# A change to a kernel

A Trainium2 kernel in raw Bass. Each change is traced through the code before it is run; then its result is given, and at the end why.

## The inputs

From the reference program:

~~~python
D_MODEL = 1024
BATCH = 1
SEQ = 256
DEPTH = 2
N_MIXERS = 2
N_MLSTM_LAYERS = (DEPTH + N_MIXERS - 1) // N_MIXERS
N_ATTN_LAYERS = DEPTH // N_MIXERS
MLSTM_HEADS = 4
MLSTM_QK_DIM = D_MODEL // (2 * MLSTM_HEADS)
MLSTM_V_DIM = D_MODEL // MLSTM_HEADS
MLSTM_CHUNK = 128
MLSTM_N_GATES = 4 * MLSTM_HEADS
MLSTM_IN_WIDTH = 2 * MLSTM_HEADS * MLSTM_QK_DIM + 2 * D_MODEL + MLSTM_N_GATES
FGATE_BIAS_LO = 3.0
FGATE_BIAS_HI = 6.0
ATTN_HEAD_DIM = 64
ATTN_Q_HEADS = D_MODEL // ATTN_HEAD_DIM
ATTN_KV_HEADS = 4
ATTN_GROUP = ATTN_Q_HEADS // ATTN_KV_HEADS
WINDOW = 128
ATTN_BLOCK = 128
ATTN_IN_WIDTH = (ATTN_Q_HEADS + 2 * ATTN_KV_HEADS) * ATTN_HEAD_DIM
ROPE_THETA = 10000.0
D_FF = -(-(8 * D_MODEL) // (3 * 256)) * 256
EPS = 1e-6
DEPTH_2 = 1
N_META = 16
BLOCK_Q = 128
RMS_EPS = 1e-6
MLA_HEADS = 16
MLA_Q_RANK = 256
MLA_KV_RANK = 128
MLA_NOPE_DIM = 64
MLA_ROPE_DIM = 32
MLA_V_DIM = 64
MLA_WIDTH = MLA_HEADS * MLA_V_DIM
FOX_HEADS = 16
FOX_HEAD_DIM = 64
def setup_inputs(seed=0):
    out = dict(first_inputs(seed))
    for name, value in second_inputs(seed + 1).items():
        if name != "x":
            out[name + "_2"] = value
    return out
def setup_inputs(seed=0):
    import zlib
    import numpy as np
    out = dict(_drawn_inputs(seed))
    spreads = {}
    factors = {'mlstm_norm_w': 3.129, 'attn_sink': 40.634, 'norm_ffn_w': 3.12}
    for name, (base, spread) in spreads.items():
        noise = np.random.default_rng([zlib.crc32(name.encode()), seed]).standard_normal(out[name].shape)
        drawn = base * np.exp(spread * noise) if base else spread * noise
        out[name] = __import__('jax').numpy.asarray(drawn.astype(out[name].dtype))
    for name, factor in factors.items():
        out[name] = (out[name] * factor).astype(out[name].dtype)
    return out
~~~

## The kernel

This version passes the check below. Parts that the changes do not touch are left out, as marked.

~~~python
from contextlib import ExitStack
import numpy as np
import concourse.bass as bass
from concourse import mybir
from concourse.alu_op_type import AluOpType as ALU
F32 = mybir.dt.float32
F32R = mybir.dt.float32r
I32 = mybir.dt.int32
ACT = mybir.ActivationFunctionType
AX = mybir.AxisListType.X
P = 128
R = 2
S = P * R
M = 16
L = M + S
D = 1024
KT = D // P
CH = 512
# ... lines 19 to 28 left out
C_AKV, C_AQ, C_AOUT = 19, 20, 22
C_C0, C_FK, C_FQ, C_FV, C_ZM, C_GA, C_BRM, C_ZF, C_GB, C_BRF, C_OUT = 35, 36, 38, 40, 42, 43, 46, 48, 49, 52, 54
# ... lines 31 to 81 left out
USE = acc_plan()
OUT_PARTS = ((0, slice(0, D)), (1, slice(0, CH)), (1, slice(CH, D)))
A_HALVES = {0: (C_AOUT, 0), 4: (C_AOUT, 1), 7: (C_AOUT + 1, 0)}
ST_TILES = {"x0": 8, "m_out": 8, "f0": 8, "x1": 8, "a_out": 8, "f1": 8, "u": 8, "cqkv": 3, "o_mla": 8, "o_fox": 8, "mixed": 8}
LAST = {("fk", 3): C_FK, ("fk", 7): C_FK + 1, ("fq", 3): C_FQ, ("fq", 7): C_FQ + 1}
for _name, _c in (("mv", C_MV), ("mout", C_MOUT), ("aout", C_AOUT), ("zm", C_ZM), ("brm", C_BRM),
                  ("ga", C_GA), ("zf", C_ZF), ("brf", C_BRF), ("gb", C_GB), ("out", C_OUT)):
    for _j in range(2):
        LAST[(_name, _j, 1)] = _c + _j * STRIDE.get(_name, 1)
for _j in range(2):
    LAST[("fv", _j, 2)] = C_FV + _j
del LAST[("brf", 1, 1)]
HALVES = {0: [(C_FK + 2, 0), (C_FK + 2, 1)]}
for _n, _keys in enumerate(RIDERS):
    if LAST.get(_keys[-1], N_CHUNKS) + 2 < N_CHUNKS and _n + 1 < 2 * NH:
        _c = LAST[_keys[-1]] + 2
        _at = _n + (len(_keys) == 2)
        HALVES.setdefault(_at, []).append((_c, 0))
        HALVES.setdefault(_at + (_c != C_FK + 3), []).append((_c, 1))
# ... lines 101 to 110 left out
def two_blocks(nc, w_main, w_side, params, rows, c_l0, c_l1, c_b2, ident_d, x_d, meta_d, pos_d, out_d):
    ctx = ExitStack()
    with ctx:
        def sb(name, shape, dt=F32):
            return ctx.enter_context(nc.sbuf_tensor(name, shape, dt))
        def sem(name):
            return ctx.enter_context(nc.semaphore(name))
        bank = [ctx.enter_context(nc.psum_tensor(f"bank{i}", [P, 512], F32)) for i in range(8)]
        acc, tp = bank[0:2], bank[2:4]
        sc_bank, as_bank = (bank[4], bank[3]), (bank[2], bank[3], bank[4], bank[6])
        def tp_bank(n):
            return bank[2] if ST["o_mla"] <= n < ST["o_fox"] + FOX_EARLY else tp[n % 2]
# ... lines 123 to 125 left out
        s_raw = sb("s_raw", [P, 2, D])
        s_hi = sb("s_hi", [P, 2, D], F32R)
        s_lo = sb("s_lo", [P, 2, D], F32R)
        h = sb("h", [P, R, D])
# ... lines 130 to 151 left out
        y_hi = s_hi[:, :, :].rearrange("p a b -> p (a b)").rearrange("p (k t) -> p k t", k=KT)
        y_lo = s_lo[:, :, :].rearrange("p a b -> p (a b)").rearrange("p (k t) -> p k t", k=KT)
# ... lines 154 to 157 left out
        XN = ar(4224, R, D)
        mqT, mkT, m_kn = ar(0, H0, S), ar(1024, H0, S), ar(2048, R, H0, DK)
        v_aug, o_gate = ar(6272, R, H0, VW), ar(8336, R, D)
# ... lines 161 to 176 left out
        cosT, sinT, a_o = ar(14720, S), ar(14976, S), ar(6272, R, D)
# ... lines 178 to 182 left out
        fkT, fqT, f_v, f_vm = ar(0, 8, L), ar(2176, 8, S), s_raw[:, :, :], ar(6272, D)
        kT, v_m, v_mm = ar(7296, NH, L), ar(11648, R, D), ar(13696, D)
        o_fox, y_mix = ar(7296, R, D), ar(9344, R, D)
# ... lines 186 to 188 left out
        meta_v = [v_mm[:, 0:CH], v_mm[:, CH:D], f_vm[:, 0:CH], f_vm[:, CH:D]]
# ... lines 190 to 193 left out
        out_sq = ar(11648, CH)
# ... lines 195 to 197 left out
        hm, um, m_tmp = ar(11904, D), ar(12928, D), ar(3328, KT, M)
        sq = ar(9840, D)
# ... lines 200 to 202 left out
        o_mla = XN
# ... lines 204 to 208 left out
        row_g = ar(6272, D)
        x_landed, w_first = [sem("x_landed0"), sem("x_landed1")], sem("w_first")
        q_hi_ok, q_lo_ok, r0_ok, r0_ps, gates_ps, mk_ps, mk_ok = (
            sem(n) for n in ("q_hi_ok", "q_lo_ok", "r0_ok", "r0_ps", "gates_ps", "mk_ps", "mk_ok"))
        w_landed = [sem("w_landed0"), sem("w_landed1")]
        w_hi_ok, w_lo_ok = sem("w_hi_ok"), sem("w_lo_ok")
        s_landed = [sem("s_landed0"), sem("s_landed1")]
        s_hi_ok, s_lo_ok, s_used = sem("s_hi_ok"), sem("s_lo_ok"), sem("s_used")
        acc_ready = [sem("acc_ready0"), sem("acc_ready1")]
        acc_free = [sem("acc_free0"), sem("acc_free1")]
        tp_ready, st_hi_ok, st_lo_ok = sem("tp_ready"), sem("st_hi_ok"), sem("st_lo_ok")
        xn_ready = sem("xn_ready")
        h_ready, h_half = sem("h_ready"), sem("h_half")
        av_ok = sem("av_ok")
        um_ok, um_ps, um_g, um_hi, um_lo, ru_ok, ru_ps, rrow_ok = (
            sem(n) for n in ("um_ok", "um_ps", "um_g", "um_hi", "um_lo", "ru_ok", "ru_ps", "rrow_ok"))
        hg_ok = sem("hg_ok")
        rs_ok, rb_ps = sem("rs_ok"), sem("rb_ps")
        ss_ok = sem("ss_ok")
        in_landed, meta_landed, c0_landed, c1_landed, c2_landed = (
            sem("in_landed"), sem("meta_landed"), sem("c0_landed"), sem("c1_landed"), sem("c2_landed"))
        pos_landed, rowg_landed = sem("pos_landed"), [sem("rowg_landed0"), sem("rowg_landed1")]
        silu_ok, g_tp, g_hi_ok, g_lo_ok = sem("silu_ok"), sem("g_tp"), sem("g_hi_ok"), sem("g_lo_ok")
        zero_ok = sem("zero_ok")
        out_landed = sem("out_landed")
# ... lines 234 to 236 left out
        gr_ok, fa_ok, fe_ok, rows_ok, hl_ok, mc_ps, mc_ok = (sem(n) for n in ("gr_ok", "fa_ok", "fe_ok", "rows_ok", "hl_ok", "mc_ps", "mc_ok"))
        kn_ps, kn_ok, bc_ps, t_ok, in_ps, ei_ok = (sem(n) for n in ("kn_ps", "kn_ok", "bc_ps", "t_ok", "in_ps", "ei_ok"))
        s0_ps, wt_ok, sd_ok, kw_ok, c_ps, c_ok, qi_ok = (sem(n) for n in ("s0_ps", "wt_ok", "sd_ok", "kw_ok", "c_ps", "c_ok", "qi_ok"))
        n_ps, rd_ok, hf_ok, n_done, hs_ok, va_ok = (sem(n) for n in ("n_ps", "rd_ok", "hf_ok", "n_done", "hs_ok", "va_ok"))
        og1_ok = sem("og1_ok")
        n_bank = (bank[6], bank[7], bank[4], bank[6])
        c_bank = (bank[5], bank[7])
        ang_ok, tab_ok, rot_ok, es_in, es_ok = (sem(n) for n in ("ang_ok", "tab_ok", "rot_ok", "es_in", "es_ok"))
        sc_ps, nm_ok, p_ok, pt_ps, pt_ok, ptm_ok, o_ps, o_ok = (
            sem(n) for n in ("sc_ps", "nm_ok", "p_ok", "pt_ps", "pt_ok", "ptm_ok", "o_ps", "o_ok"))
        k_ok, cum_ok = sem("k_ok"), sem("cum_ok")
        f_ps, f1_ok, f2_ok, ncum_ok, kpe_ps, kp_ok, kr_ps = (
            sem(n) for n in ("f_ps", "f1_ok", "f2_ok", "ncum_ok", "kpe_ps", "kp_ok", "kr_ps"))
# ... lines 250 to 256 stand in the diff
        @block.sync
        def _(sp):
            def main_half(c, g):
                dst = w_raw[:, g, :, :].rearrange("p k n -> p (k n)")
                sp.dma_start(dst, w_main[c, g]).then_inc(w_landed[g], 16)
            def main(c):
# ... lines 263 to 296 left out
            for c, units in ((C_FK, (U_K, U_V)), (C_FK + 1, (U_Q, U_Q + 1)), (C_FQ, (U_Q + 2,)), (C_FQ + 1, (U_Q + 3,))):
# ... lines 298 to 300 left out
            with sp.Fori(C_FV, N_CHUNKS) as c:
                main(c)
            out_rows = out_d.rearrange("(r p) d -> p r d", p=P)
            for i, (r, part) in enumerate(OUT_PARTS):
                sp.wait_ge(z_ok, Z_GATED + i + 1)
                sp.dma_start(out_rows[:, r, part], XN[:, r, part]).then_inc(out_landed, 16)
            sp.wait_ge(out_landed, 16 * len(OUT_PARTS))
        @block.gpsimd
        def _(pool):
# ... lines 310 to 319 left out
            for hh in range(H0):
# ... lines 321 to 335 left out
                n = USE[("mo", hh // 2, hh % 2)]
                pool.wait_ge(acc_free[n % 2], n // 2 + 1)
# ... lines 338 to 340 left out
            pool.dma_start(hm[0:M, :], meta_d).then_inc(meta_landed, 16)
            pool.dma_start(a_mask, c_l1.rearrange("p (r s) -> p r s", r=R)).then_inc(c1_landed, 16)
            pool.dma_start(pos_i[:, :], pos_d.to_broadcast([P, S])).then_inc(pos_landed, 16)
            pool.wait_ge(h_ready, 3)
            pool.dma_start(b2c, c_b2[:, 0:L + S]).then_inc(c2_landed, 16)
            pool.dma_start(b2k, c_b2[:, L + S:]).then_inc(c2_landed, 16)
# ... lines 347 to 357 stand in the diff
                pe.matmul(out, ah, bh, start=first, stop=False)
                pe.matmul(out, ah, bl, start=False, stop=False)
                return pe.matmul(out, al, bh, start=False, stop=last)
            def acc_wait(key):
                n = USE[key]
                if n >= 2:
                    pe.wait_ge(acc_free[n % 2], n // 2)
                return acc[n % 2]
            def done(ins, key):
                ins.then_inc(acc_ready[USE[key] % 2], 1)
            def tok_cols(t):
                return slice(0, P) if t == 2 else slice(M + t * P, M + (t + 1) * P)
            def part_a(c, key, t, k0, k1, sh=x_hi, sl=x_lo, n0=0, n1=CH, moved=0):
                bank_ = acc_wait(key) if k0 == 0 else acc[USE[key] % 2]
# ... lines 372 to 381 left out
            def part_meta(c, key, k0, k1):
                bank_ = acc_wait(key) if k0 == 0 else acc[USE[key] % 2]
# ... lines 384 to 391 left out
            def part_b(c, key, b, t0, k0=0, k1=KT):
                bank_ = acc_wait(key) if k0 == 0 else acc[USE[key] % 2]
# ... lines 394 to 400 left out
            def evacuated(*keys):
                for key in keys:
                    pe.wait_ge(acc_free[USE[key] % 2], USE[key] // 2 + 1)
# ... lines 404 to 432 left out
            def xn(r, k):
                return XN[:, r, k * P:(k + 1) * P]
# ... lines 435 to 440 left out
            def halves_tile(c, key, b0, k, to=None):
                bank_ = to
                if to is None:
                    bank_ = acc_wait(key) if k == 0 else acc[USE[key] % 2]
# ... lines 445 to 466 left out
            for k0 in (0, KT // 2):
                for i in range(2):
# ... lines 469 to 472 left out
                    elif i == 0:
                        pe.wait_ge(r0_ok, 1)
                        for r in range(R):
                            turned = pe.transpose(bank[4][:, r * P:(r + 1) * P], stat[:, 24 + r:25 + r].to_broadcast([P, P]), ident[:, :])
                        turned.then_inc(r0_ps, 1)
# ... lines 478 to 557 left out
            def m_out_tiles(k):
                for r in range(R):
                    part_a(C_MOUT, ("mout", 0, r), r, k, k + 1, sh=y_hi, sl=y_lo, moved=M)
# ... lines 561 to 569 left out
            mixer_rest("mout", C_MOUT, "f0", y_hi, y_lo)
            def ffn(layer, mixer, next_st):
                name, c0, u0 = f"ffn{layer}", C_FFN[layer], U_DOWN[layer]
                n0 = USE[(name, 0, 0)]
                def up(f, j, transposes):
                    slot = (c0 + j) % 2
                    for r in range(R):
                        b_ = (n0 + r) % 2
                        pe.wait_ge(acc_free[b_], (n0 + r) // 2 + f)
                        for k in range(KT):
# ... lines 580 to 584 left out
                            ins = mm3(acc[b_][:, :], x_hi[:, k, cols], x_lo[:, k, cols],
                                      w_hi[:, slot, k, :], w_lo[:, slot, k, :], k == 0, k == KT - 1)
                        ins.then_inc(acc_ready[b_], 1)
                def turn(f):
                    for r in range(R):
                        pe.wait_ge(acc_free[(n0 + r) % 2], (n0 + r) // 2 + f + 1)
# ... lines 591 to 628 left out
                def first(k, r):
# ... lines 630 to 632 left out
                    ins = mm3(acc[(n0 + r) % 2][:, :], x_hi[:, k, cols], x_lo[:, k, cols],
# ... lines 634 to 636 left out
                for r in range(R):
                    pe.wait_ge(acc_free[(n0 + r) % 2], (n0 + r) // 2)
# ... lines 639 to 662 left out
            def a_value_tiles(k):
                bank_ = acc_wait(("av",)) if k == 0 else acc[USE[("av",)] % 2]
# ... lines 665 to 716 left out
            def a_out_turn(k):
# ... lines 718 to 721 left out
                to_stationary("a_out", lambda r, k: a_o[:, r, k * P:(k + 1) * P], None, 0, ks=(k,))
            def a_out_tiles(k):
                st_wait("a_out", k)
                for r in range(R):
                    part_a(C_AOUT, ("aout", 0, r), r, k, k + 1, sh=y_hi, sl=y_lo, moved=M)
# ... lines 727 to 758 left out
            mixer_rest("aout", C_AOUT, "f1", y_hi, y_lo)
# ... lines 760 to 769 left out
            part_b(C_FK, ("fk", 0), 0, 0)
# ... lines 771 to 778 left out
            part_b(C_FK, ("fk", 1), 1, 0)
            pe.wait_ge(kp_ok, 1)
            pe.matmul(bank[6][:, 0:L], k_sum[0:64, :], kp[0:64, :], start=True, stop=True).then_inc(kr_ps, 1)
            part_b(C_FK, ("fk", 2), 2, 0)
# ... lines 783 to 786 left out
            part_b(C_FK, ("fk", 3), 3, 0, 0, KT // 2)
            cqkv_turn(2)
            part_b(C_FK, ("fk", 3), 3, 0, KT // 2, KT)
# ... lines 790 to 815 left out
            def mla_query(n):
                if n < 3:
                    b = acc_wait(("uq", n))
                else:
                    b = bank[2]
                    if n > 3:
                        pe.wait_ge(uq_ok, n - 3)
# ... lines 823 to 832 left out
                else:
                    ins.then_inc(uq_ps, 1)
# ... lines 835 to 870 left out
            def meta_turn(g):
                pe.wait_ge(mp_ok, GROUP * (g + 1))
                if g == 0:
                    pe.wait_ge(uq_ok, GROUP + 1)
                pe.wait_ge(st_lo_ok, (ST["o_mla"], ST["o_mla"] + 4, ST["o_mla"] + 8, ST["o_fox"] + FOX_EARLY)[g])
# ... lines 876 to 884 left out
            def spread(key):
                i = list(SPREADS.values()).index(key)
                pe.wait_ge(uq_ok, list(SPREADS)[i] + 1)
# ... lines 888 to 895 left out
            def rider(key, half):
                kind = key[0]
                if kind in ("fk", "fq"):
                    b = key[1]
                    c = (C_FK if kind == "fk" else C_FQ) + b // 4
                    part_b(c, key, b % 4, 0 if kind == "fk" else M)
                    return
                c = {"fv": C_FV, "zm": C_ZM, "brm": C_BRM, "ga": C_GA, "zf": C_ZF, "brf": C_BRF, "gb": C_GB,
                     "out": C_OUT}[kind] + key[1] * STRIDE.get(kind, 1)
                if kind == "fv" and key[2] == 0:
                    pe.wait_ge(xm_ok, 1)
                    part_meta(c, key, 4 * half, 4 * half + 4)
                    return
                t = key[2] - 1 if kind == "fv" else key[2]
                y = kind in ("brm", "brf")
                part_a(c, key, t, 4 * half, 4 * half + 4, sh=y_hi if y else x_hi, sl=y_lo if y else x_lo,
                       moved=M if y else 0)
            def riders(keys, half):
                if len(keys) == 2:
                    rider(keys[half], 0)
                elif keys:
                    rider(keys[0], half)
            def head_scores(n):
                if n < 3:
                    evacuated(("uq", n))
                else:
                    pe.wait_ge(uq_ok, n - 2)
# ... lines 923 to 933 left out
            def o_fox_turn(k):
                to_stationary("o_fox", lambda r, k: o_fox[:, r, k * P:(k + 1) * P], z_ok, 10, ks=(k,))
# ... lines 936 to 990 left out
            def o_fox_rows(r, k):
                return o_fox[:, r, k * P:(k + 1) * P]
            def mixed_rows(r, k):
                return y_mix[:, r, k * P:(k + 1) * P]
            y_tiles("o_fox", o_fox_rows, {FOX_EARLY: 12}, C_BRF, [("brf", 0, r) for r in range(R)], y_hi, y_lo, M, FOX_EARLY)
            for half in range(2):
                rider(("brf", 1, 0), half)
            to_stationary("mixed", mixed_rows, z_ok, 14, ks=range(2))
            for half in range(2):
                rider(("brf", 1, 1), half)
            y_tiles("mixed", mixed_rows, {4: 16}, C_OUT, [("out", 0, r) for r in range(R)], x_hi, x_lo, 0, 2)
            for r in range(R):
                for half in range(2):
                    rider(("out", 1, r), half)
        @block.scalar
        def _(act):
            def split_main(c, slot):
                for g in range(2):
                    act.wait_ge(w_landed[g], 16 * c + 16)
                    act.activation(w_hi[:, slot, 4 * g:4 * g + 4, :], w_raw[:, g, :, :], ACT.Copy).then_inc(w_hi_ok, 1)
            def split_side(u, after=None):
                act.wait_ge(s_landed[u % 2], 16 * (u // 2 + 1))
                if after is not None:
                    act.wait_ge(acc_ready[USE[after] % 2], USE[after] // 2 + 1)
                act.activation(s_hi[:, u % 2, :], s_raw[:, u % 2, :], ACT.Copy).then_inc(s_hi_ok, 1)
            def acc_in(key):
                n = USE[key]
                act.wait_ge(acc_ready[n % 2], n // 2 + 1)
                return acc[n % 2]
            def freed(ins, key):
                ins.then_inc(acc_free[USE[key] % 2], 1)
                if key in LAST and [key] not in RIDERS and LAST[key] + 2 < N_CHUNKS:
                    split_main(LAST[key] + 2, LAST[key] % 2)
            def carry(out, key, width=CH, scale=1.0, rows=P):
                b = acc_in(key)
                freed(act.activation(out, b[0:rows, 0:width], ACT.Copy, scale=scale), key)
            def meta_in(out, rest, key, width):
                b = acc_in(key)
                act.activation(rest[0:M, 0:width], b[2 * M:3 * M, 0:width], ACT.Copy)
                act.activation(out, b[0:M, 0:width], ACT.Copy).then_inc(acc_free[USE[key] % 2], 1)
# ... lines 1031 to 1039 left out
            def sums(name, src, after, value, scratch=XN):
                act.wait_ge(after, value)
                for r in range(R):
                    ins = act.activation(scratch[:, r, :], src[:, r, :], ACT.Square, accum_out=stat[:, r:r + 1])
                ins.then_inc(ss_ok, 1)
# ... lines 1045 to 1054 left out
            def split_half(c, slot, g):
                act.wait_ge(w_landed[g], 16 * c + 16)
                act.activation(w_hi[:, slot, 4 * g:4 * g + 4, :], w_raw[:, g, :, :], ACT.Copy).then_inc(w_hi_ok, 1)
            act.wait_ge(zero_ok, 1)
            act.activation(stat[:, 30:31], stat[:, 30:31], ACT.Square)
# ... lines 1060 to 1062 left out
            for k in range(KT):
# ... lines 1064 to 1071 left out
                if k in (2, 3):
                    r = k - 2
                    ins = act.activation(XN[:, r, :], h[:, r, :], ACT.Square, accum_out=stat[:, r:r + 1])
                    if r:
                        ins.then_inc(ss_ok, 1)
            split_side(0)
            split_half(1, 1, 0)
            split_half(1, 1, 1)
# ... lines 1080 to 1083 left out
            acc_in(("mq", 1))
# ... lines 1085 to 1092 left out
            for c in range(2):
                for r in range(R):
# ... lines 1095 to 1098 left out
                    else:
                        key = ("mv", c, r)
                        act.activation(v_aug[:, r, 2 * c:2 * c + 2, 0:DV], acc_in(key)[:, :], ACT.Copy,
                                       scale=stat[:, 24 + r:25 + r]).then_inc(acc_free[USE[key] % 2], 1)
# ... lines 1103 to 1105 left out
            def squares(hh):
                act.wait_ge(n_done, 2 * hh + 2)
                for r in range(R):
                    ins = act.activation(m_sq[:, 4 * r + hh, :], XN[:, r, hh * DV:(hh + 1) * DV], ACT.Square,
                                         accum_out=stat[:, 4 * (hh // 2) + 2 * r + hh % 2:4 * (hh // 2) + 2 * r + hh % 2 + 1])
                if hh % 2:
                    ins.then_inc(ss_ok, 1)
            def gate_in_0(hh):
                key = ("mo", hh // 2, hh % 2)
                b = acc_in(key)
                freed(act.activation(o_gate[:, hh % 2, hh // 2 * CH:(hh // 2 + 1) * CH], b[:, :], ACT.Tanh,
                                     scale=half_0[:, hh % 2:hh % 2 + 1]), key)
            m2_tile = lambda k: y_hi[:, k, :]
            for hh in range(H0):
# ... lines 1120 to 1131 left out
                split_half(C_MO + 1 + hh // 2, 1 - hh // 2, hh % 2)
# ... lines 1133 to 1139 left out
                for r in range(R):
                    n = 4 * hh + 2 * r
                    act.wait_ge(rd_ok, 2 * hh + r + 1)
                    act.activation(XN[:, r, hh * DV:(hh + 1) * DV], n_bank[2 * r][:, 0:DV], ACT.Copy,
# ... lines 1144 to 1148 left out
            def mixer_out(name, c, ffn_st, gain):
                acc_in((name, 0, 1))
# ... lines 1151 to 1156 left out
                def square(r):
                    return act.activation(XN[:, r, :], h[:, r, :], ACT.Square, accum_out=stat[:, r:r + 1])
                tile(0, 1)
                acc_in((name, 1, 1))
# ... lines 1161 to 1166 left out
                square(1).then_inc(ss_ok, 1)
# ... lines 1168 to 1173 left out
                split_half(c + 3, slot, 1)
            mixer_out("mout", C_MOUT, "f0", "norm_ffn0")
            def ffn(layer, after):
                c0, u0, n0 = C_FFN[layer], U_DOWN[layer], USE[(f"ffn{layer}", 0, 0)]
                def gate(f):
                    for r in range(R):
                        act.wait_ge(acc_ready[(n0 + r) % 2], (n0 + r) // 2 + f + 1)
                        act.activation(ffn_nat[:, 0, r, :], acc[(n0 + r) % 2][:, 0:256], ACT.Silu,
                                       scale=stat[:, 24 + r:25 + r]).then_inc(silu_ok, 1)
                def turned(f, hi=ffh):
                    act.wait_ge(g_tp, FB * layer + f + 1)
                    act.activation(hi, bank[2][:, :].rearrange("p (k t) -> p k t", k=2), ACT.Copy).then_inc(g_hi_ok, 1)
                def block_(f, j, last=False, first=False):
                    if not first:
                        turned(f - 1)
# ... lines 1189 to 1191 left out
                    for s in range(2):
                        slot = (u0 + s) % 2
                        hi = s_hi[:, slot, :]
                        if last and s:
                            turned(f, last_gh)
# ... lines 1197 to 1205 left out
                turned(0)
                split_main(c0 + 2, c0 % 2)
                block_(1, 1, first=True)
                if layer == 0:
                    act.wait_ge(meta_landed, 16)
                    act.activation(um[0:M, :], hm[0:M, :], ACT.Square, accum_out=stat[0:M, 0:1]).then_inc(ss_ok, 1)
# ... lines 1212 to 1221 left out
                for g in range(2):
                    split_half(c0 + FB + 1, c0 % 2, g)
# ... lines 1224 to 1234 left out
            acc_in(("ak",))
            for g in range(2):
                split_half(C_AQ + 1, (C_AQ + 1) % 2, g)
# ... lines 1238 to 1257 left out
            for n in range(NH):
# ... lines 1259 to 1261 left out
                act.activation(a_pt[:, n % 2, :, :], bank[5][:, :].rearrange("p (a b) -> p a b", a=4), ACT.Copy).then_inc(pt_ok, 1)
                if n + NG - 1 < NH:
                    a_exps(n + NG - 1)
                if n in A_HALVES:
                    c, g = A_HALVES[n]
                    split_half(c, c % 2, g)
# ... lines 1268 to 1275 stand in the diff
            def u_():
                def square(row, col):
                    act.drain()
                    return act.activation(sq, row, ACT.Square, accum_out=stat[:, col:col + 1])
                gains = lambda k: gain_u[:, k:k + 1]
                split_st("u", x_tile(x_hi), gains, ks=range(4))
                act.wait_ge(h_ready, 4)
                square(h[:, 0, :], 0)
                split_st("u", x_tile(x_hi), gains, ks=(4,))
                square(h[:, 1, :], 1).then_inc(ss_ok, 1)
# ... lines 1286 to 1289 left out
                square(XN[:, 0, :], 2)
                split_st("u", x_tile(x_hi), gains, ks=(7,))
                square(XN[:, 1, :], 3).then_inc(ss_ok, 1)
# ... lines 1293 to 1299 left out
            for i in range(3):
                act.activation(cqn[:, i, 0:256], cn[:, i, 0:256], ACT.Square, accum_out=stat[:, i:i + 1])
                ins = act.activation(cqn[:, i, 256:384], cn[:, i, 256:384], ACT.Square, accum_out=stat[:, 3 + i:4 + i])
            ins.then_inc(ss_ok, 1)
            act.activation(stat[:, 31:32], stat[:, 31:32], ACT.Exp, scale=0.0)
            split_main(C_FK + 1, (C_FK + 1) % 2)
# ... lines 1306 to 1310 left out
            for p in range(0, 8, 2):
                if p % 4 < 2:
                    b = acc_in(("uk", p))
# ... lines 1314 to 1345 left out
            def gate_in(key):
                b = acc_in(key)
# ... lines 1348 to 1356 left out
                out = y_mix if key[0] == "ga" else XN
                freed(act.activation(out[:, key[2], key[1] * CH:(key[1] + 1) * CH], b[:, :], ACT.Tanh,
                                     scale=half_u[:, key[2]:key[2] + 1]), key)
            def turn_halves(n):
                for c, g in HALVES.get(n, ()):
                    split_half(c, c % 2, g)
            def rider(key):
                kind = key[0]
                if kind in ("fk", "fq"):
                    if key in LAST:
                        acc_in(key)
                elif kind == "fv":
                    if key[1:] == (0, 0):
                        act.wait_ge(s_lo_ok, N_UNITS)
                    cols = slice(key[1] * CH, (key[1] + 1) * CH)
                    if key[2] == 0:
                        meta_in(f_vm[0:M, cols], fv_rest, key, CH)
                    else:
                        carry(f_v[:, key[2] - 1, cols], key, scale=scale_u[:, key[2] - 1:key[2]])
                elif kind in ("brm", "brf"):
                    if key in LAST and LAST[key] + 2 < N_CHUNKS:
                        acc_in(key)
                        if [key] not in RIDERS:
                            split_main(LAST[key] + 2, LAST[key] % 2)
                elif kind == "out":
                    carry(o_fox[:, key[2], key[1] * CH:(key[1] + 1) * CH], key)
                else:
                    gate_in(key)
# ... lines 1385 to 1398 left out
            for n in range(2 * NH):
# ... lines 1400 to 1402 left out
                if len(keys) == 2:
                    rider(keys[0])
                if n == 2 * NH - 1:
                    meta_turned(GROUP_ENDS[n])
                if n in MLA_TURNS:
                    split_st("o_mla", lambda k: y_hi[:, k, :], ks=MLA_TURNS[n])
                if n in FOX_TURNS:
                    split_st("o_fox", lambda k: y_hi[:, k, :], ks=FOX_TURNS[n])
# ... lines 1411 to 1414 left out
                if keys:
                    rider(keys[-1])
                turn_halves(n)
                if n in (1, 5):
                    act.wait_ge(uq_ps, n // 4 * 4 + 1)
# ... lines 1420 to 1422 left out
            for g in range(2):
                split_half(C_BRF + 1, (C_BRF + 1) % 2, g)
            split_st("o_fox", lambda k: y_hi[:, k, :], ks=range(4, KT))
            for i, key in enumerate(TAIL_KEYS):
                if i == len(TAIL_KEYS) - 1:
                    split_st("mixed", x_tile(x_hi), lambda k: 0.5, ks=(0, 1))
                rider(key)
            acc_in(TAIL_KEYS[-1])
# ... lines 1431 to 1442 stand in the diff
                for g in range(2):
                    dve.wait_ge(w_hi_ok, 2 * c + g + 1)
                    dve.tensor_tensor(w_lo[:, slot, 4 * g:4 * g + 4, :], w_raw[:, g, :, :],
                                      w_hi[:, slot, 4 * g:4 * g + 4, :], ALU.subtract).then_inc(w_lo_ok, 1)
            def rest_side(u):
                dve.wait_ge(s_hi_ok, u + 1)
# ... lines 1449 to 1452 left out
            def acc_in(key):
                n = USE[key]
                dve.wait_ge(acc_ready[n % 2], n // 2 + 1)
                return acc[n % 2]
            def rest_st(name, hi, lo, scale=None, a=M, ks=None):
                for k in range(ST_TILES[name]) if ks is None else ks:
                    n = ST[name] + k
                    dve.wait_ge(st_hi_ok, n + 1)
                    src = tp_bank(n)[:, a:L]
                    if scale is None:
                        ins = dve.tensor_tensor(lo(k), src, hi(k), ALU.subtract)
                    else:
                        ins = dve.scalar_tensor_tensor(out=lo(k), in0=src, scalar=scale(k), in1=hi(k),
                                                       op0=ALU.mult, op1=ALU.subtract)
                    ins.then_inc(st_lo_ok, 1)
            def rstd_steps(name, parts, rows=P, first=0, out=24):
                i, n = RMS[name], sum(w for w, _ in parts)
                dve.wait_ge(ss_ok, i + 1)
# ... lines 1471 to 1498 left out
            def rest_both(name, scale, c, slot, first=0, second=True, hi=None, lo=None):
                for k in range(first, KT):
                    rest_st(name, hi or x_tile(x_hi), lo or x_tile(x_lo), scale, ks=(k,))
# ... lines 1502 to 1508 left out
            def scaled_rows(src):
                for r in range(R):
                    ins = dve.tensor_scalar(XN[:, r, :], src[:, r, :], root_col(r), None, ALU.mult)
                return ins
            def rest_half(c, slot, g):
                dve.wait_ge(w_hi_ok, 2 * c + g + 1)
                dve.tensor_tensor(w_lo[:, slot, 4 * g:4 * g + 4, :], w_raw[:, g, :, :],
                                  w_hi[:, slot, 4 * g:4 * g + 4, :], ALU.subtract).then_inc(w_lo_ok, 1)
            dve.wait_ge(in_landed, 32)
            for k in range(KT):
                rest_st("x0", x_tile(x_hi), x_tile(x_lo), lambda k: pcol("norm_mix0", k), ks=(k,))
# ... lines 1520 to 1524 left out
            rest_half(1, 1, 0)
            rstd("x0", [(R, D)])
# ... lines 1527 to 1535 left out
            rest_half(1, 1, 1)
            for i in range(2):
                n = USE[("mq", i)]
                scaled_pair(mqT[:, 2 * i:2 * i + 2, :], acc_in(("mq", i)), DK ** -0.5, acc_free[n % 2])
# ... lines 1540 to 1580 left out
            rest_half(3, 1, 0)
            dve.drain()
            dve.tensor_scalar(rn, rm, -1.0, None, ALU.mult)
            rest_half(3, 1, 1)
# ... lines 1585 to 1605 left out
            def gated(pair):
                dve.wait_ge(og1_ok, 2 * pair + 2)
                for hh in (2 * pair, 2 * pair + 1):
                    for r in range(R):
                        xs = XN[:, r, hh * DV:(hh + 1) * DV]
# ... lines 1611 to 1614 left out
            m2_tiles = dict(hi=lambda k: y_hi[:, k, :], lo=lambda k: y_lo[:, k, :])
            def m_out_rest(ks):
                rest_st("m_out", scale=lambda k: pcol("mlstm_norm", k), ks=ks, **m2_tiles)
            dve.wait_ge(c0_landed, 16)
            dve.wait_ge(mc_ok, 1)
            for hh in range(H0):
# ... lines 1621 to 1638 left out
                if hh < H0 - 2:
                    rest_half(C_MO + 1, 1, hh)
                elif hh == H0 - 1:
                    rest_half(C_MO + 2, 0, 0)
                dve.drain()
                for r in range(R):
                    for d in range(2):
# ... lines 1646 to 1657 left out
                        else:
# ... lines 1659 to 1663 left out
                            xs = XN[:, r, hh * DV:(hh + 1) * DV]
# ... lines 1665 to 1676 left out
            def mixer_out(name, ch, ffn_st, gain):
                for c in range(2):
                    for r in range(R):
                        key = (name, c, r)
                        if (c, r) == (1, 1):
                            rest_st(ffn_st, x_tile(x_hi), x_tile(x_lo), lambda k: pcol(gain, k), ks=range(2))
                        b = acc_in(key)
                        hs = h[:, r, c * CH:(c + 1) * CH]
                        dve.tensor_tensor(hs, hs, b[:, :], ALU.add).then_inc(acc_free[USE[key] % 2], 1)
# ... lines 1686 to 1689 left out
                tile = lambda *ks: rest_st(ffn_st, x_tile(x_hi), x_tile(x_lo), lambda k: pcol(gain, k), ks=ks)
                slot, steps = (ch + 1) % 2, rstd_steps(ffn_st, [(R, D)])
# ... lines 1692 to 1732 left out
            def meta_rows():
                rstd("meta", [(1, D)], rows=M, out=28)
                dve.tensor_scalar(um[0:M, :], hm[0:M, :], stat[0:M, 28:29], None, ALU.mult).then_inc(um_ok, 1)
            def ffn(layer, first_tiles, after):
                c0, u0, n0 = C_FFN[layer], U_DOWN[layer], USE[(f"ffn{layer}", 0, 0)]
                def product(f, between=None):
                    for r in range(R):
                        if r and between is not None:
                            between()
                        b_ = (n0 + r) % 2
                        dve.wait_ge(silu_ok, 2 * FB * layer + 2 * f + r + 1)
                        dve.scalar_tensor_tensor(out=ffn_nat[:, 1, r, :], in0=acc[b_][:, 256:512], scalar=root_col(r),
                                                 in1=ffn_nat[:, 0, r, :], op0=ALU.mult, op1=ALU.mult).then_inc(acc_free[b_], 1)
                def turned(f, hi=ffh, lo=ffl):
# ... lines 1747 to 1749 left out
                def block_(f, j, last=False, first=False, between=None):
                    if not first:
                        turned(f - 1)
                    product(f, between)
                    if not last:
                        rest_main(c0 + f + 2, (c0 + j) % 2)
                    for s in range(2):
                        slot = (u0 + s) % 2
                        hi, lo = s_hi[:, slot, :], s_lo[:, slot, :]
                        if last and s:
                            turned(f, last_gh, last_gl)
# ... lines 1761 to 1767 left out
                turned(0)
                rest_main(c0 + 2, c0 % 2)
                block_(1, 1, first=True)
                block_(2, 2, between=angles if layer == 0 else None)
# ... lines 1772 to 1774 left out
                block_(FB - 2, 1, between=meta_rows if layer == 0 else None)
                block_(FB - 1, 2, last=True)
                rest_half(c0 + FB + 1, c0 % 2, 0)
# ... lines 1778 to 1790 left out
            def rotated(key, out):
                b = acc_in(key)
# ... lines 1793 to 1795 left out
                dve.tensor_tensor(a_sin, both, sin2, ALU.mult).then_inc(acc_free[USE[key] % 2], 1)
# ... lines 1797 to 1800 left out
            def x1_tiles(ks):
                rest_st("x1", x_tile(x_hi), x_tile(x_lo), lambda k: pcol("norm_mix1", k), ks=ks)
            def x1():
                x1_tiles((2, 3))
                rest_half(C_AQ, C_AQ % 2, 1)
                x1_tiles(range(4, KT))
                rstd("x1", [(R, D)])
# ... lines 1808 to 1815 left out
                n = USE[("av",)]
                dve.wait_ge(acc_free[n % 2], n // 2 + 1)
# ... lines 1818 to 1822 left out
            for g in range(2):
                rest_half(C_AQ + 1, (C_AQ + 1) % 2, g)
# ... lines 1825 to 1877 left out
            for j in range(NG):
                if j:
                    group_attended(j - 1)
                if j < NG - 1:
                    group_masked(j + 1)
                if j < 2:
                    rest_half(C_AOUT, C_AOUT % 2, j)
# ... lines 1885 to 1895 stand in the diff
                              g.rearrange("p (k t) -> p k t", t=1).to_broadcast([P, KT, M]), ALU.mult).then_inc(um_g, 1)
            dve.tensor_tensor(gain_u, g, pcol("norm_final", 0, KT), ALU.mult)
            dve.wait_ge(um_hi, 1)
            dve.tensor_tensor(x_lo[:, :, 0:M], m_tmp, x_hi[:, :, 0:M], ALU.subtract).then_inc(um_lo, 1)
            mixer_out("aout", C_AOUT, "f1", "norm_ffn1")
            def u_tiles(ks):
                rest_st("u", x_tile(x_hi), x_tile(x_lo), lambda k: gain_u[:, k:k + 1], ks=ks)
            def u_():
                u_tiles((2, 3))
                dve.wait_ge(rowg_landed[0], 16)
                for r in range(R):
# ... lines 1907 to 1915 stand in the diff
                dve.drain()
                dve.wait_ge(ss_ok, RMS["u"] + 1)
                dve.tensor_tensor(stat[:, 2:4], stat[:, 2:4], half_u, ALU.mult)
                dve.drain()
                rstd("u", [(R, D)], first=2)
# ... lines 1921 to 1926 stand in the diff
            dve.wait_ge(ru_ps, 1)
            dve.tensor_copy(r_row[:, M:L], bank[6][:, 0:S])
            dve.drain()
            def keys_scaled(b):
                bk = acc_in(("fk", b))
                dve.tensor_tensor(fkT[:, b, :], bk[:, 0:L], r_row, ALU.mult).then_inc(acc_free[USE[("fk", b)] % 2], 1)
            def queries_scaled(b):
                bk = acc_in(("fq", b))
                dve.scalar_tensor_tensor(out=fqT[:, b, :], in0=bk[:, 0:S], scalar=HD ** -0.5, in1=r_row[:, M:L],
                                         op0=ALU.mult, op1=ALU.mult).then_inc(acc_free[USE[("fq", b)] % 2], 1)
# ... lines 1937 to 1946 left out
            rest_half(C_FK + 1, (C_FK + 1) % 2, 0)
            keys_scaled(2)
            rest_st("cqkv", x_tile(cst_h, 0), x_tile(cst_l, 0), lambda k: pcol("q_norm", k), a=0)
# ... lines 1950 to 1955 left out
            for p in range(1, 8, 2):
                if p % 4 < 2:
                    b = acc_in(("uk", p))
# ... lines 1959 to 1963 left out
                ins.then_inc(acc_free[USE[("uk", p)] % 2] if p % 4 < 2 else uk_dve, 1)
            rest_side(U_Q)
            rest_half(C_FK + 1, (C_FK + 1) % 2, 1)
# ... lines 1967 to 1976 left out
            def query(n):
                if n < 3:
                    b, free = acc_in(("uq", n)), acc_free[USE[("uq", n)] % 2]
                else:
                    dve.wait_ge(uq_ps, n - 2)
                    b, free = bank[2], uq_ok
# ... lines 1983 to 1990 left out
            def gate(key):
# ... lines 1992 to 1999 left out
                if key in ZN:
                    i, z = ZN[key], acc[USE[key] % 2]
                    t = z_t[:, i % 2, :]
                    dve.wait_ge(th_ok, i + 1)
                    out = (o_mla if key[0] == "zm" else o_fox)[:, r, cols]
                    dve.scalar_tensor_tensor(out=t, in0=t, scalar=1.0, in1=z[:, :], op0=ALU.add,
                                             op1=ALU.mult).then_inc(acc_free[USE[key] % 2], 1)
# ... lines 2007 to 2011 left out
                b, y = acc_in(key), y_mix[:, r, cols]
                g = y if key[0] == "brm" else XN[:, r, cols]
                gate_key = ("ga" if key[0] == "brm" else "gb", c, r)
                dve.wait_ge(acc_free[USE[gate_key] % 2], USE[gate_key] // 2 + 1)
                ins = dve.scalar_tensor_tensor(out=g, in0=g, scalar=1.0, in1=b[:, :], op0=ALU.add, op1=ALU.mult)
                ins.then_inc(acc_free[USE[key] % 2], 1)
# ... lines 2018 to 2034 left out
            def group_out(g):
# ... lines 2036 to 2038 left out
                for r in range(R):
                    ins = dve.tensor_tensor((o_mla if g < 2 else o_fox)[:, r, cols].rearrange("p (a e) -> p a e", a=GROUP),
# ... lines 2041 to 2056 left out
            for r in range(R):
                dve.tensor_scalar(h[:, r, :], XN[:, r, :], fin_u[:, r:r + 1], None, ALU.mult)
# ... lines 2059 to 2064 left out
            for n in range(2 * NH):
# ... lines 2066 to 2080 left out
                dve.tensor_copy(pt[:, 0:384], bank[5][:, 0:384]).then_inc(pt_ok, 1)
                if n + 2 < NH or n in FOX_PAIRS:
                    head_masked(n + 2)
                if n in SPREADS:
                    spread(SPREADS[n])
                turned = ()
                if n in MLA_TURNS:
# ... lines 2088 to 2099 stand in the diff
                    take[keys[1][0]](keys[1][1])
# ... lines 2101 to 2106 stand in the diff
            group_out(2 * NH // GROUP - 1)
            for r in range(R):
                out = o_fox[:, r, CH:D]
                dve.scalar_tensor_tensor(out=out, in0=z_t[:, r, :], scalar=half_u[:, r:r + 1], in1=out, op0=ALU.mult,
                                         op1=ALU.mult).then_inc(z_ok, 1)
            rest_half(C_BRF + 1, (C_BRF + 1) % 2, 0)
            rest_st("o_fox", lambda k: y_hi[:, k, :], lambda k: y_lo[:, k, :], ks=range(4, KT))
            rest_half(C_BRF + 1, (C_BRF + 1) % 2, 1)
            for i, key in enumerate(TAIL_KEYS):
                if i == len(TAIL_KEYS) - 1:
                    rest_st("mixed", x_tile(x_hi), x_tile(x_lo), lambda k: 0.5, ks=(0, 1))
                gate(key)
# ... lines 2119 to 2130 stand in the diff
                    dve.drain()
                    dve.scalar_tensor_tensor(out=y if step < 2 else root_col(0), in0=t, scalar=1.5, in1=y, op0=ALU.add, op1=ALU.mult)
                dve.drain()
            for c in range(2):
                half = slice(c * CH, (c + 1) * CH)
                for r in range(R):
                    if c == 0:
                        n = USE[("out", c, r)]
                        dve.wait_ge(acc_free[n % 2], n // 2 + 1)
                        dve.tensor_tensor(XN[:, r, half], o_fox[:, r, half], row_g[:, half], ALU.mult)
                        continue
# ... lines 2142 to 2149 stand in the diff
                                                     in1=h[:, r, part], op0=ALU.mult, op1=ALU.add).then_inc(z_ok, 1)
def k_tiles(w):
    return w.reshape(-1, P, w.shape[1]).transpose(1, 0, 2)
def main_chunks(i):
    def cols(w, idx=None):
        w = w if idx is None else w[:, idx]
        n = w.shape[1]
        for a in range(0, n, CH):
            part = w[:, a:a + CH]
            if part.shape[1] < CH:
                part = np.concatenate([part, np.zeros((D, CH - part.shape[1]), part.dtype)], 1)
# ... lines 2161 to 2190 left out
def side_units(i):
    g = i["mlstm_w_in"][0][:, 3072:]
    gates = np.zeros((D, P), g.dtype)
    for q in range(4):
        gates[:, 32 * q:32 * q + H0] = g[:, q * H0:(q + 1) * H0]
    units = [k_tiles(gates).reshape(P, D)]
    for j in range(2):
        units += list(i["ffn_w_out"][j].reshape(2 * FB, P, D))
    kv = i["w_ukv_2"][0].reshape(P, NH, 2, HD)
    units += [kv[:, :, 0].reshape(P, D), kv[:, :, 1].reshape(P, D)]
# ... lines 2201 to 2204 left out
    for j in range(4):
        units.append(k_tiles(q[:, 4 * j:4 * j + 4].reshape(256, CH)).reshape(P, D))
# ... lines 2207 to 2245 left out
def kernel(**inputs):
# ... lines 2247 to 2250 left out
    rows = np.stack([np.broadcast_to(i["norm_final_w"], (P, D)), np.broadcast_to(i["post_norm_g_2"][0], (P, D))])
# ... lines 2252 to 2259 left out
    out = nc.dram_tensor("out_dram", (S, D), F32, kind="ExternalOutput").ap()
    two_blocks(nc, *aps, out)
    r = run_bass_kernel_spmd(nc, [arrays], core_ids=[0])
    return r.results[0]["out_dram"].reshape(1, S, D)
~~~

## The check

Each version is built for the chip and then run in the instruction-level simulator with its race detector on. The run must end, and the outputs must be finite and agree with the reference within bounds. A version can fail by a data race, a semaphore race, a deadlock, NaN or inf, wrong values, a read of memory that it has not written, or a refusal by the build. The simulator fills memory that was never written with NaN and refuses most reads of bytes that still belong to an earlier tile. The race detector takes semaphore waits and drains, with what follows from them, as order. Queue order serves between TensorE's matmuls and transposes, except in the row-tile case below; on another engine it does not order a compute instruction's write after an earlier compute instruction's read, whatever the distance. It also counts as data races, when nothing orders them, two engines on one PSUM bank and 32-partition quadrant, reads included; two matmuls from different row tiles of one tiling mode into one bank and quadrant; and two Pool instructions in which different Q7 cores both read or both write the same 16 partitions, the cores being counted from each operand's start partition. A wait on an engine's compute instruction covers its earlier compute instructions. Most reads of SBUF or PSUM bytes last written under another tensor's name are refused, padding included.

## Change 1, to the kernel above

~~~diff
--- before.py
+++ after.py
@@ -250,7 +250,7 @@
         th_ok, z_ok, meta_part, xm_ok = sem("th_ok"), sem("z_ok"), sem("meta_part"), sem("xm_ok")
         vm_ok, uk_ps, uk_act, uk_dve = sem("vm_ok"), sem("uk_ps"), sem("uk_act"), sem("uk_dve")
         mp_ok, og_ps, og_ok, rep_ok, vu_ok = sem("mp_ok"), sem("og_ps"), sem("og_ok"), sem("rep_ok"), sem("vu_ok")
-        uq_ps, uq_ok, pm_ok = sem("uq_ps"), sem("uq_ok"), sem("pm_ok")
+        uq_ps, uq_ok = sem("uq_ps"), sem("uq_ok")
         sp_ps, sp_ok, mt_ps, mt_ok = sem("sp_ps"), sem("sp_ok"), sem("mt_ps"), sem("mt_ok")
         uk_bank = {2: bank[5], 3: bank[7]}
         A1, A2, A3 = 0, NH, 2 * NH
@@ -347,11 +347,6 @@
             pool.dma_start(row_g, rows[0]).then_inc(rowg_landed[0], 16)
             pool.wait_ge(og_ok, 4)
             pool.dma_start(row_g, rows[1]).then_inc(rowg_landed[1], 16)
-            pool.wait_ge(rowg_landed[1], 16)
-            for r in range(R):
-                n = USE[("out", 1, r)]
-                pool.wait_ge(acc_free[n % 2], n // 2 + 1)
-                pool.tensor_tensor(XN[:, r, CH:D], o_fox[:, r, CH:D], row_g[:, CH:D], ALU.mult).then_inc(pm_ok, 1)
         @block.tensor
         def _(pe):
             def mm3(out, ah, al, bh, bl, first, last):
@@ -1268,8 +1263,7 @@
                 if n >= NH - NG:
                     i = n - (NH - NG)
                     split_st("a_out", lambda k: y_hi[:, k, :], ks=(2 * i, 2 * i + 1))
-                    if i == 1:
-                        split_half(C_AOUT + 1, (C_AOUT + 1) % 2, 1)
+            split_half(C_AOUT + 1, (C_AOUT + 1) % 2, 1)
             act.wait_ge(um_g, 1)
             act.activation(x_hi[:, :, 0:M], m_tmp, ACT.Copy).then_inc(um_hi, 1)
             mixer_out("aout", C_AOUT, "f1", "norm_ffn1")
@@ -1431,12 +1425,13 @@
             split_both("mixed", lambda k: 0.5, C_OUT + 1, (C_OUT + 1) % 2, first=2)
             for c in range(2):
                 for r in range(R):
+                    if c == 0:
+                        rider(("out", c, r))
                     act.drain()
-                    ins = act.activation(out_sq, acc_in(("out", c, r))[:, :], ACT.Square,
+                    ins = act.activation(out_sq, acc_in(("out", c, r))[:, :] if c else o_fox[:, r, 0:CH], ACT.Square,
                                          accum_out=stat[:, 2 + 2 * r + c:3 + 2 * r + c])
                     if c == 1:
                         ins.then_inc(ss_ok, 1)
-                    rider(("out", c, r))
         @block.vector
         def _(dve):
             def rest_main(c, slot):
@@ -1885,11 +1880,10 @@
                     rotated(("aq", 2 + j), aqT[:, 2 + j, :, :])
                 elif j == 2:
                     rest_half(C_AOUT + 1, (C_AOUT + 1) % 2, 0)
-            rest_st("a_out", lambda k: y_hi[:, k, :], lambda k: y_lo[:, k, :], ks=range(4))
-            rest_half(C_AOUT + 1, (C_AOUT + 1) % 2, 1)
-            rest_st("a_out", lambda k: y_hi[:, k, :], lambda k: y_lo[:, k, :], ks=(4, 5))
+            rest_st("a_out", lambda k: y_hi[:, k, :], lambda k: y_lo[:, k, :], ks=range(6))
             group_attended(NG - 1)
             rest_st("a_out", lambda k: y_hi[:, k, :], lambda k: y_lo[:, k, :], ks=(6, 7))
+            rest_half(C_AOUT + 1, (C_AOUT + 1) % 2, 1)
             dve.wait_ge(um_ps, 1)
             g = pcol("pre_norm", 0, KT)
             dve.tensor_tensor(m_tmp, bank[6][:, 0:KT * M].rearrange("p (k t) -> p k t", k=KT),
@@ -1907,9 +1901,7 @@
                     dve.tensor_tensor(XN[:, r, :], h[:, r, :], row_g, ALU.mult).then_inc(hg_ok, 1)
                     u_tiles((4 + r,))
                 next_sides(1, (0,))
-                u_tiles((6,))
-                rest_half(C_FK, C_FK % 2, 1)
-                u_tiles((7,))
+                u_tiles((6, 7))
                 rstd("fin", [(R, D)])
                 dve.tensor_copy(fin_u, stat[:, 24:26])
                 dve.tensor_tensor(half_u, stat[:, 24:26], stat[:, 24:26], ALU.mult)
@@ -1921,6 +1913,7 @@
                 dve.tensor_tensor(scale_u, fin_u, stat[:, 24:26], ALU.mult)
                 dve.drain()
                 dve.tensor_scalar(half_u, scale_u, 0.5, None, ALU.mult).then_inc(ru_ok, 1)
+                rest_half(C_FK, C_FK % 2, 1)
                 next_sides(1, (1,))
             ffn(1, u_tiles, u_)
             dve.memset(r_row[:, 0:M], 1.0)
@@ -2088,12 +2081,11 @@
                     turned = [("o_mla", k) for k in MLA_TURNS[n]]
                 if n in FOX_TURNS:
                     turned = [("o_fox", k) for k in FOX_TURNS[n]]
-                for name, k in turned[0:1]:
+                for name, k in turned:
                     rest_st(name, lambda k: y_hi[:, k, :], lambda k: y_lo[:, k, :], ks=(k,))
                 for c, g in HALVES.get(n - 1, ()):
-                    rest_half(c, c % 2, g)
-                for name, k in turned[1:]:
-                    rest_st(name, lambda k: y_hi[:, k, :], lambda k: y_lo[:, k, :], ks=(k,))
+                    if (c, g) != (C_FV, 1):
+                        rest_half(c, c % 2, g)
                 if n and n % GROUP == 0:
                     group_out(n // GROUP - 1)
                 if len(keys) == 2:
@@ -2101,6 +2093,8 @@
                 elif keys:
                     gate(keys[-1])
                     after_key(keys[-1])
+                if (C_FV, 1) in HALVES.get(n, ()):
+                    rest_half(C_FV, C_FV % 2, 1)
                 if n in (1, 5):
                     rest_side(U_Q + 2 + n // 4)
             head_root(2 * NH - 1)
@@ -2119,12 +2113,13 @@
                 after_key(key)
             rest_both("mixed", lambda k: 0.5, C_OUT + 1, (C_OUT + 1) % 2, first=2)
             dve.wait_ge(rowg_landed[1], 16)
-            def row_root():
+            def row_root(between):
                 x, y, t = stat[:, 8:9], stat[:, 16:17], stat[:, 0:1]
                 dve.tensor_scalar(x, t, 1.0 / D, EPS, ALU.mult, ALU.add)
                 dve.drain()
                 dve.tensor_scalar(y.bitcast(I32), x.bitcast(I32), -0.5, float(0x5F3759DF), ALU.mult, ALU.add)
                 dve.tensor_scalar(x, x, -0.5, None, ALU.mult)
+                between()
                 for step in range(3):
                     dve.drain()
                     dve.scalar_tensor_tensor(out=t, in0=y, scalar=y, in1=x, op0=ALU.mult, op1=ALU.mult)
@@ -2142,8 +2137,7 @@
                     dve.wait_ge(ss_ok, RMS[f"post{r}"] + 1)
                     dve.tensor_tensor(stat[:, 0:1], stat[:, 2 + 2 * r:3 + 2 * r], stat[:, 3 + 2 * r:4 + 2 * r], ALU.add)
                     dve.drain()
-                    row_root()
-                    dve.wait_ge(pm_ok, r + 1)
+                    row_root(lambda: dve.tensor_tensor(XN[:, r, half], acc[USE[("out", c, r)] % 2][:, :], row_g[:, half], ALU.mult))
                     for rr, part in OUT_PARTS:
                         if rr == r:
                             dve.scalar_tensor_tensor(out=XN[:, r, part], in0=XN[:, r, part], scalar=root_col(0),
~~~

### Trace

1. The hunks, in order.
- Semaphore `pm_ok` is removed.
- Pool: the wait on `rowg_landed[1]`, the waits on `acc_free` and two products into `XN[:, r, CH:D]` are removed.
- ACT: `split_half(C_AOUT + 1, ..., 1)` moves after the head loop (`w_landed[1]`, `w_hi_ok`).
- ACT tail: `rider(("out", c, r))` runs only for c = 0 and before the Square, which then reads `o_fox[:, r, 0:CH]`. For c = 1 the Square reads `acc`.
- DVE: `rest_half(C_AOUT + 1, ..., 1)` moves after all `a_out` tiles.
- DVE: `rest_half(C_FK, ..., 1)` moves after the `ru_ok` increment (two hunks).
- DVE head loop: all turned tiles come before the halves. Half `(C_FV, 1)` is taken in trip n, no longer in n + 1.
- `row_root` gains `between`, a DVE product from `acc[...]` into `XN[:, r, CH:D]`. The `pm_ok` wait goes.

2. Can the moved `(C_AOUT + 1, 1)` half close a wait cycle? `C_AOUT + 1` = 23, slot 1. ACT now issues all `a_out` splits (i = 0 to 3, tiles 0 to 7) before it. DVE issues `rest_st("a_out")` 0 to 7 before `rest_half`, which waits `w_hi_ok >= 2*23 + 2 = 48`. PE's `a_out_tiles` use `C_AOUT` = 22. `split_half` waits `w_landed[1] >= 16*23 + 16`, a DMA that needs the raw half of chunk 22 consumed, and `rest_half(C_AOUT, ..., j)` for j < 2 does that earlier. The order of `w_hi_ok` and `w_lo_ok` increments is kept: half 0 of chunk 23, then half 1. PE's waits in lines 727 to 769 are left out.

3. The moved `(C_FK, 1)` half. Chunk 36, wait `w_hi_ok >= 74`. No printed `rest_half` lies between the old and new place, so the `w_lo_ok` sequence is unchanged. A cycle needs `u_tiles((7,))` or `ss_ok` to depend on `w_lo_ok` = 74. The printed ACT `u_` shows only splits of "u", Squares with their drains and the wait on `h_ready` before the second `ss_ok` increment; lines 1286 to 1289 and 1293 to 1299 are left out.

4. The `(C_FV, 1)` half. `C_FV` = 40 = `C_FK + 4` = `LAST[("fq", 3)] + 2`, so `_c != C_FK + 3` holds: half 0 is at `_at`, half 1 at `_at + 1`. DVE takes half 0 in trip `_at + 1` through `HALVES.get(n - 1)`, then half 1 at the end of the same trip, so the values 81 and 82 stay in order. ACT's `turn_halves(_at + 1)` follows its `rider(keys[-1])`, and DVE has already issued `take[keys[1][0]](keys[1][1])` or `gate(keys[-1])` before the new wait. Whether another half of `HALVES[_at + 1]` precedes `(40, 1)` depends on `RIDERS`, which is left out.

5. ACT tail, c = 0. `carry` writes `o_fox[:, r, 0:CH]` and increments `acc_free`; `act.drain()` follows; the Square reads the same bytes. The drain orders that read after the write. `out_sq` is rewritten each trip behind the same drain. In `freed`, `LAST[("out", 0, 1)] + 2` = 56; the split is unaffected by the move. DVE's c = 0 product still waits `acc_free[n % 2] >= n // 2 + 1`, given by the carry, and two SBUF readers of `o_fox` do not conflict.

6. Missing `acc_free` for c = 1. Let n0 = `USE[("out", 0, 0)]`; the four groups run in PE order (0,0), (0,1), (1,0), (1,1) and alternate banks. Groups (1,0) and (1,1) wait in `acc_wait` for the frees of (0,0) and (0,1), which remain. PE issues nothing after `rider(("out", 1, r), half)`. The only waiter on the last two frees was the removed Pool block. No wait is left unmet.

7. Do ACT and DVE meet on one PSUM bank for c = 1? The Trainium skill, "PSUM — Partial Sum Buffer", states that two engines on one bank and quadrant collide even when both read.
- r = 0: ACT does `acc_in(("out", 1, 0))`, Squares the bank, increments `ss_ok`. DVE waits `ss_ok >= RMS["post0"] + 1`, then reads that bank in `between()`. The increment rides on the Square, so ACT's read and PE's writes are both ordered before it.
- ACT's next Square reads the bank of (1,1), the other one, as PE's writes do.
- r = 1: DVE waits `RMS["post1"] + 1`, then reads the second bank. ACT has no later instruction.
The number of `ss_ok` increments is unchanged at two. Lines 2142 to 2149 show the wait before `row_root`, which closes the question.

8. Operand legality of `between`. One PSUM input (fp32), one SBUF input, an SBUF output, all `[128, 512]`. One tensor input from PSUM is allowed on VectorE. The lambda is called at once, so `c`, `r`, `half` hold 1, r, `512:1024`. `row_g` is covered by `dve.wait_ge(rowg_landed[1], 16)`.

9. The write of `XN[:, r, CH:D]` against earlier accesses. The last printed users are ACT's "gb" gate write and DVE's own `g = XN[:, r, cols]` product for "brf". ACT's accesses precede the Square whose `ss_ok` increment DVE waits on. DVE's earlier accesses precede the `dve.drain()` just before `row_root`. Output DMAs for r = 0 read `XN[:, 0, :]` only; the r = 1 product writes row block 1. The final `scalar_tensor_tensor` reads the product after the drains of the three steps and the closing drain.

10. Neighbours inside `row_root`. `between` touches no `stat` column, and `step` 0 opens with `dve.drain()`. The product is the same value as before, since the carry copied `acc` with scale 1.0.

11. What order did `pm_ok` carry beyond the product? Pool waited on ACT's carry of (1, r), which DVE then inherited. That carry's write of `o_fox[:, r, CH:D]` is gone. ACT instructions after the (1,0) Square are one drain and one Square, writing `out_sq` and `stat[:, 5:6]`. DVE in trip r = 0 uses columns 0, 2, 3, 8, 16 and `root_col(0)`; none is 5. DVE reads columns 4 and 5 only after the second `ss_ok` wait.

12. The moved carry against PE's reads of `o_fox[:, r, 0:CH]`. The `o_fox` transposes precede the "out" matmuls on PE, and the carry waits on `acc_ready` through `acc_in`, which covers them.

13. Weighing. No printed line shows an unordered access, an unmet wait or an illegal operand. The riskiest new access is DVE's read of the `acc` bank in `between()`, closed by `dve.wait_ge(ss_ok, RMS[f"post{r}"] + 1)`. The remaining doubt is a cycle or a shifted `w_lo_ok` count from the three moved halves, where PE's and SP's waits are left out. The forecast is a pass.

Verdict before the run: it passes the check (chance of passing: 77 in 100).

### Result

The version passed the check. It also gave the right result on a Trainium2 chip.

## Why change 1 passed

A near version failed with a data race:

~~~text
PsumBankConflict: PSUM bank conflict (core 0): Activation READ(bank0) and the earlier DVE READ(bank0) both use PSUM bank 0, partitions 0-31, and nothing orders them: the earlier instruction is DVE instruction #1052 and engine Activation is only synchronized with DVE instructions through #1049.
Prior Instruction I-8313 : DVE TensorTensor wait:S[acc_ready0]>=66 out=[dt.float32@arena_set+4224:[[17232, 128], [1, 512]]] in=[dt.float32@bank0_set:[[512, 128], [1, 512]], dt.float32@arena_set+6272:[[17232, 128], [1, 512]]] op=AluOpType.mult  update:S[acc_free0]++1
[cut]
~~~

From that version to this one (the hunks that bear on the fault; 3 others are left out):

~~~diff
--- before.py
+++ after.py
@@ -1427,8 +1426,11 @@
             for c in range(2):
                 for r in range(R):
+                    if c == 0:
+                        rider(("out", c, r))
                     act.drain()
-                    ins = act.activation(out_sq, acc_in(("out", c, r))[:, :], ACT.Square,
+                    ins = act.activation(out_sq, acc_in(("out", c, r))[:, :] if c else o_fox[:, r, 0:CH], ACT.Square,
                                          accum_out=stat[:, 2 + 2 * r + c:3 + 2 * r + c])
-                    ins.then_inc(ss_ok if c else sq_ok, 1)
+                    if c == 1:
+                        ins.then_inc(ss_ok, 1)
         @block.vector
         def _(dve):
@@ -2118,4 +2120,5 @@
                 dve.tensor_scalar(y.bitcast(I32), x.bitcast(I32), -0.5, float(0x5F3759DF), ALU.mult, ALU.add)
                 dve.tensor_scalar(x, x, -0.5, None, ALU.mult)
+                between()
                 for step in range(3):
                     dve.drain()
@@ -2127,12 +2130,13 @@
                 half = slice(c * CH, (c + 1) * CH)
                 for r in range(R):
-                    key = ("out", c, r)
-                    dve.tensor_tensor(XN[:, r, half], acc_in(key)[:, :], row_g[:, half], ALU.mult).then_inc(acc_free[USE[key] % 2], 1)
                     if c == 0:
+                        n = USE[("out", c, r)]
+                        dve.wait_ge(acc_free[n % 2], n // 2 + 1)
+                        dve.tensor_tensor(XN[:, r, half], o_fox[:, r, half], row_g[:, half], ALU.mult)
                         continue
                     dve.wait_ge(ss_ok, RMS[f"post{r}"] + 1)
                     dve.tensor_tensor(stat[:, 0:1], stat[:, 2 + 2 * r:3 + 2 * r], stat[:, 3 + 2 * r:4 + 2 * r], ALU.add)
                     dve.drain()
-                    row_root()
+                    row_root(lambda: dve.tensor_tensor(XN[:, r, half], acc[USE[("out", c, r)] % 2][:, :], row_g[:, half], ALU.mult))
                     for rr, part in OUT_PARTS:
                         if rr == r:
~~~

The change gives one PSUM bank two readers: for c = 1, ACT's Square and DVE's new product in `between()` both read the `acc` bank of `("out", 1, r)`. The rule comes from the Trainium skill, "PSUM — Partial Sum Buffer": two engines on one bank and quadrant collide, reads included, with error 1004 and mostly wrong read data.

The line that keeps them apart is `dve.wait_ge(ss_ok, RMS[f"post{r}"] + 1)`, issued before `row_root`. The increment rides on the Square, and the Square follows `acc_in`, so ACT's read and PE's writes both precede DVE's read. For c = 0 DVE stays off PSUM: it waits on `acc_free` and reads the copy in `o_fox`.

In the near version the product `dve.tensor_tensor(XN[:, r, half], acc_in(key)[:, :], row_g[:, half], ALU.mult)` stood first in the loop, behind `acc_ready` alone, as did ACT's Square. The message prints the DVE side, I-8313: it waits on `acc_ready0`, multiplies `bank0` by the arena at 6272 (`row_g`), writes at 4224, the start of `XN` (so c = 0, r = 0), and increments `acc_free0`. The ACT instruction is cut from the message; it is likely the Square of the same group. The `ss_ok` wait also stood in that version, but after the product and only for c = 1. Message and skill page agree.

The trace in hindsight. The forecast was right. Step 7 decided it: it asked whether ACT and DVE meet on the `acc` bank and closed the question with the `ss_ok` wait, the fault class of the near version. Step 5 covered c = 0, the pair likely named in the message.



Steps 2, 3 and 4 rested on left-out lines: PE's and SP's waits, ACT's lines 1286 to 1289 and 1293 to 1299, and `RIDERS`. Steps 6 and 7 took the alternation of banks from PE's order, since `acc_plan` is not printed. The run ending with correct values settles step 13's doubt about a cycle or a shifted `w_lo_ok` count from the three moved halves.

To carry over. When a change lets a second engine read a matmul result directly from PSUM, check that one reader waits for the other's read, for example on a semaphore incremented by that read or by a later compute instruction of its engine. Both waiting on the producer's semaphore leaves the two reads unordered on one bank and quadrant.
